# Transformer layer: three attention branches, gated merge, convolutional MLP, final norm

A Trainium2 kernel in Tile, and a series of changes to it. Each change is traced through the code, then its result is given.

The kernel streams weight pieces with DMAs from the sync queue and splits each into a high and a low F32R part on ScalarE and VectorE, so that three TensorE matmuls stand for one float32 product. The `filler` generator issues the projection and gate matmuls in order and yields their estimated times, which a loop adds up; tasks for the norm, the position bias, the gate sums and the four groups of attention heads are stepped in between when their time is due. PSUM banks are shared by tag (`s0`, `s1`, `pt`, `o`, and four `acc` slots), and weight parts rotate through six slots each, with four more each from the `mlp` pool later. After `drain(lambda: not tasks)` the `attn` pool is closed and the `mlp` pool takes its bytes for the convolutional MLP and the final norm. Dependencies between engines are tracked per tile, and the framework generates the waits.

## The kernel

This version passes the check below.

~~~python
from contextlib import ExitStack
import concourse.bass as bass
import concourse.tile as tile
from concourse import mybir
from concourse._compat import with_exitstack
F32 = mybir.dt.float32
F32R = mybir.dt.float32r
AF = mybir.ActivationFunctionType
OP = mybir.AluOpType
P = 128
S = 256
D = 1024
KD = D // P
HD = 64
FF = 2816
NF = FF // P
EPS = 1e-6
NEG = -1e30
SCALE = HD ** -0.5
NBUCKET = 32
ROWS = 384
RAW_BUFS = 5
HL_BUFS = 6
MORE_BUFS = 4
LEAD = 4
N_WARM = 7
N_FILL = 3
TAIL = 4
AT = dict(norm=3.0, positions=9.23, out0=26.0, out1=20.0, gates=18.2, sums=24.0,
          fours=(37.46, 53.0, 68.5, 83.5), mm=18.0)
DL = dict(pos=1.0, sq0=0.5, sq1=0.53, rs=1.0, row=1.0, q=1.98, g1=0.47, g2=0.64, s1=1.0, s2=1.43,
          s3=1.0, b=0.8, qk=1.9, half=2.0, ex=2.6, sc=1.3, fl=1.2, va=1.9, vh=0.9)
PAUSES = (9, 16)
def downs_after():
    out, d = [], 0
    for j in range(NF):
        if j >= 2 and j not in PAUSES:
            out.append(d)
            d += 1
        else:
            out.append(None)
    assert d == NF - TAIL
    return out
class Weights:
    def __init__(self, nc, pool, pieces, loaded):
        self.nc, self.pool, self.pieces = nc, pool, pieces
        self.raw, self.parts = dict(enumerate(pieces[:loaded])), {}
        self.steps = [(i, cs) for i, p in enumerate(pieces) for cs in self.spans(i, p.shape[1])]
        self.done = dict.fromkeys(("load", "hi", "lo"), 0)
        self.done["load"] = sum(i < loaded for i, _ in self.steps)
        self.shifted = set()
        self.more = None
    @staticmethod
    def spans(i, size):
        cuts = {0: (0, size // 4, size // 2, size), 1: (0, size // 2, size),
                2: (0, size // 2, size), 3: (0, size // 2, size)}.get(i, (0, size))
        return [slice(a, b) for a, b in zip(cuts, cuts[1:])]
    def count(self, kind):
        n = self.done[kind]
        return self.steps[n][0] if n < len(self.steps) else len(self.pieces)
    @property
    def n_hi(self):
        return self.count("hi")
    @property
    def n_lo(self):
        return self.count("lo")
    def part(self, i, name):
        if self.more is not None:
            pool, first = self.more
            if i >= first and (i - first) % (HL_BUFS + MORE_BUFS) >= HL_BUFS:
                return pool.tile([P, 1024], F32R, name=name, tag=name + "m", bufs=MORE_BUFS)
        t = self.pool.tile([P, 1024 + 64], F32R, name=name, tag=name, bufs=HL_BUFS)
        return t[:, 16:16 + 1024] if i in self.shifted else t[:, :1024]
    def step(self, kind):
        i, cs = self.steps[self.done[kind]]
        self.done[kind] += 1
        src = self.pieces[i]
        size = src.shape[1]
        if kind == "load":
            if cs.start == 0:
                t = self.pool.tile([P, 1024], F32, name="raw", tag="raw", bufs=RAW_BUFS)
                self.raw[i] = t[:, :size]
            self.nc.sync.dma_start(self.raw[i][:, cs], src[:, cs])
        elif kind == "hi":
            self.load_to(i + 1)
            if cs.start == 0:
                self.parts[i] = [self.part(i, "whi")[:, :size]]
            self.nc.scalar.activation(self.parts[i][0][:, cs], self.raw[i][:, cs], AF.Copy)
        else:
            while self.done["hi"] < self.done["lo"]:
                self.step("hi")
            if cs.start == 0:
                self.parts[i].append(self.part(i, "wlo")[:, :size])
            hi, lo = self.parts[i]
            self.nc.vector.tensor_sub(lo[:, cs], self.raw[i][:, cs], hi[:, cs].bitcast(F32))
            if cs.stop == size:
                self.raw.pop(i)
                self.load_to(i + 1 + RAW_BUFS)
    def load_to(self, n):
        while self.count("load") < min(n, len(self.pieces)):
            self.step("load")
    def hi_to(self, n):
        while self.n_hi < min(n, len(self.pieces)):
            self.step("hi")
    def prep_to(self, n):
        while self.n_lo < min(n, len(self.pieces)):
            self.step("lo")
    def use(self, i, lead=LEAD, ahead=0):
        self.prep_to(i + 1 + lead)
        self.hi_to(self.n_lo + ahead)
        return self.parts.pop(i)
@with_exitstack
def hybrid_kernel(ctx: ExitStack, tc: tile.TileContext, x, head, ln_f, w_main, w_v1, w_v2, table,
                  cols, out):
    nc = tc.nc
    PSUM = bass.MemoryType.PSUM
    ctx.enter_context(tc.manual_schedule())
    const = ctx.enter_context(tc.tile_pool(name="const", bufs=1))
    wpool = ctx.enter_context(tc.tile_pool(name="wpool", bufs=1))
    act = ctx.enter_context(tc.tile_pool(name="act", bufs=1))
    dram = ctx.enter_context(tc.tile_pool(name="dram", bufs=1, space=bass.MemoryType.DRAM))
    ps = ctx.enter_context(tc.tile_pool(name="ps", bufs=1, space=PSUM))
    def bank(tag, shape, bufs=1):
        return ps.tile([P, 512], F32, name=tag, tag=tag, bufs=bufs)[:, :shape]
    xt = act.tile([P, 2, D], F32, name="xt")
    G = act.tile([P, 3, 2, D], F32, name="G")
    def parts_T(offset):
        t = act.tile([P, 2 * KD * S + 48], F32R, name="oT", tag="oT", bufs=1)
        t = t[:, offset:offset + 2 * KD * S].rearrange("p (h k s) -> p h k s", h=2, s=S)
        return [t[:, 0], t[:, 1]]
    attn_ctx = ExitStack()
    at = attn_ctx.enter_context(tc.tile_pool(name="attn", bufs=1))
    main = [w_main[i] for i in range(w_main.shape[0])]
    v1 = [w_v1[:, i:min(i + 780, 2080)] for i in range(0, 2080, 780)]
    v2 = [w_v2[i] for i in range(w_v2.shape[0])]
    at.tile([P, 56], F32, name="pad3")
    begin = at.tile([P, 8 + 4 * 1536], F32, name="begin")
    at_start = begin[:, 0:KD + 512]
    gain1, begin = begin[:, 0:KD], begin[:, KD:].rearrange("p (i c) -> p i c", i=4)
    W = Weights(nc, wpool, [begin[:, i, S:S + 1024] for i in range(4)] + v1 + main[0:4] + v2
                + main[4:], 4)
    W.shifted = {*range(4), *range(7, 11), *range(15, 52)}
    nxt = [0]
    def piece(lead=LEAD):
        nxt[0] += 1
        return W.use(nxt[0] - 1, lead, 1)
    nc.scalar.preload_act_table_set("natural_log_exp_and_others")
    begin_flat = begin.rearrange("p i c -> p (i c)")
    x_at = [begin[:, k // 2, (k % 2) * 1280:(k % 2) * 1280 + S] for k in range(KD)]
    cuts = [0, 512, 1024, 1536] + [768 * i for i in range(3, 9)]
    nc.sync.dma_start(at_start, head[:, 0:KD + cuts[1]])
    for a, b in zip(cuts[1:], cuts[2:]):
        nc.sync.dma_start(begin_flat[:, a:b], head[:, KD + a:KD + b])
    cv = const.tile([P, 208], F32, name="cv")[:, :4 * 2 * NF + KD + 12]
    tab = const.tile([34, 12 + ROWS], F32, name="tab")
    const.tile([P, 48], F32, name="pad0")
    ln2 = cv[:, 8 * NF:8 * NF + KD]
    bfb, skb = (cv[:, a:b] for a, b in ((4 * 2 * NF + KD, 4 * 2 * NF + KD + 4),
                                        (4 * 2 * NF + KD + 4, 4 * 2 * NF + KD + 12)))
    relx, oneh = tab[:, 0:12], tab[:, 12:]
    W.load_to(5)
    nc.sync.dma_start(tab, table)
    W.load_to(7)
    for t in range(2):
        nc.sync.dma_start(xt[:, t, :], x[t * P:(t + 1) * P, :])
    nc.sync.dma_start(cv, cols)
    warm = const.tile([P, P], F32, name="warm")
    nc.vector.memset(warm, 0.0)
    wps = bank("s0", P)
    for i in range(N_WARM):
        nc.tensor.matmul(wps, warm, warm, start=True, stop=True)
    ident = const.tile([P, P], F32, name="ident")
    nc.gpsimd.memset(ident, 0.0)
    nc.gpsimd.affine_select(out=ident, in_=ident, pattern=[[-1, P]], compare_op=OP.not_equal,
                            fill=1.0, base=0, channel_multiplier=1)
    tri = const.tile([P, S], F32, name="tri")
    nc.gpsimd.memset(tri, 1.0)
    nc.gpsimd.affine_select(out=tri[:, 0:P], in_=tri[:, 0:P], pattern=[[1, P]],
                            compare_op=OP.is_ge, fill=0.0, base=0, channel_multiplier=-1)
    mask = const.tile([P, S], F32, name="mask")
    nc.gpsimd.memset(mask, 0.0)
    nc.gpsimd.affine_select(out=mask[:, P:S], in_=mask[:, P:S], pattern=[[-1, P]],
                            compare_op=OP.is_ge, fill=NEG, base=0, channel_multiplier=1)
    skn = const.tile([P, 16], F32, name="skn")[:, :8]
    nc.gpsimd.tensor_scalar(skn, skb, -1.0, None, op0=OP.mult)
    def qk_tiles(n, name):
        return at.tile([P, n, S], F32, name=name)
    def v_tiles(n, name):
        return [at.tile([P, n, 2, HD], F32, name=name + x) for x in "01"]
    qB, qA, qC = qk_tiles(2, "qB"), qk_tiles(2, "qA"), qk_tiles(4, "qC")
    kB, kA, kC = qk_tiles(2, "kB"), qk_tiles(2, "kA"), qk_tiles(1, "kC")
    vB, vA, vC = v_tiles(2, "vB"), v_tiles(2, "vA"), v_tiles(1, "vC")
    def mm3(o, lhs, rhs, start, stop, **kw):
        (lh, ll), (rh, rl) = lhs, rhs
        nc.tensor.matmul(o, lh, rh, start=start, stop=False, **kw)
        nc.tensor.matmul(o, ll, rh, start=False, stop=False, **kw)
        nc.tensor.matmul(o, lh, rl, start=False, stop=stop, **kw)
    def small(shape, name, bufs=2):
        return act.tile([P] + shape, F32, name=name, tag=name, bufs=bufs)
    def rstd_start(a, b, name):
        v = small(list(a.shape[1:]), name + "v")
        nc.vector.scalar_tensor_tensor(v, a, EPS, b, op0=OP.add, op1=OP.add)
        r = small(list(a.shape[1:]), name + "r")
        nc.scalar.activation(r, v, AF.Ln)
        nc.scalar.activation(r, r, AF.Exp, scale=-0.5)
        return v, r
    def rstd_end(v, r, name):
        shape = list(v.shape[1:])
        t = small(shape, name + "t")
        if shape == [1]:
            nc.vector.scalar_tensor_tensor(t, r, v, r, op0=OP.mult, op1=OP.mult)
        else:
            nc.vector.tensor_mul(t, r, r)
            nc.vector.tensor_mul(t, t, v)
        nc.vector.tensor_scalar(t, t, -0.5, 1.5, op0=OP.mult, op1=OP.add)
        r2 = small(shape, name + "q")
        nc.vector.tensor_mul(r2, r, t)
        return r2
    def rstd_of(a, b, name):
        return rstd_end(*rstd_start(a, b, name), name)
    def square_sum(junk, src, ss):
        nc.scalar.activation(junk, src, AF.Square, scale=D ** -0.5, accum_out=ss)
    def across(r, name, tag, bufs=1):
        diag = [const.tile([P, P], F32, name="diag", tag="diag", bufs=2) for _ in range(2)]
        for t in range(2):
            nc.vector.tensor_scalar(diag[t], ident, r[:, t:t + 1], None, op0=OP.mult)
        row = const.tile([P, S], F32, name=name)
        pr = []
        def mm():
            pr.append(bank(tag, S, bufs))
            for t in range(2):
                nc.tensor.matmul(pr[0][:, t * P:(t + 1) * P], tri[:, P:S], diag[t], start=True,
                                 stop=True)
        return row, mm, lambda: nc.scalar.activation(row, pr[0], AF.Copy)
    def split(hi, lo, src):
        nc.scalar.activation(hi, src, AF.Copy)
        nc.vector.tensor_sub(lo, src, hi.bitcast(F32))
    hT = [act.tile([P, KD, S], F32R, name=n, tag=n, bufs=1) for n in ("hThi", "hTlo")]
    def x_hi(k, on_vector=False):
        src, sc = x_at[k], gain1[:, k:k + 1]
        if on_vector:
            nc.vector.tensor_scalar(hT[0][:, k], src, sc, None, op0=OP.mult)
        else:
            nc.scalar.activation(hT[0][:, k], src, AF.Identity, scale=sc)
        return lambda: nc.vector.scalar_tensor_tensor(
            hT[1][:, k], src, sc, hT[0][:, k].bitcast(F32), op0=OP.mult, op1=OP.subtract)
    low = x_hi(0, True)
    W.step("hi")
    low()
    W.step("lo")
    W.step("hi")
    W.step("lo")
    for k in range(1, 8):
        low = x_hi(k, k == 1)
        W.step("hi")
        low()
        W.step("lo")
    rs = {}
    done = set()
    now = [0.0]
    tasks = []
    def spawn(task, when=0.0):
        tasks.append((when, task))
    def norm1():
        ss = small([2, 2], "ss")
        for t in range(2):
            for half in range(2):
                hs = slice(half * 512, (half + 1) * 512)
                square_sum(G[:, 1, t, hs], xt[:, t, hs], ss[:, t, half:half + 1])
            yield DL["sq%d" % t]
        v, r = rstd_start(ss[:, :, 0], ss[:, :, 1], "n")
        yield DL["rs"]
        rs[1] = rstd_end(v, r, "n")
        rs["row1"], mm, copy = across(rs[1], "row1", "s1")
        yield at_time("mm")
        mm()
        yield DL["row"]
        copy()
        done.add("row1")
    def at_time(name):
        return max(0.0, AT[name] - now[0])
    toepA = at.tile([P, 4, S], F32, name="toepA")
    toepC = G[:, 2].rearrange("p t (h s) -> p (t h) s", s=S)
    def positions():
        trow = bank("s0", ROWS)[0:12, :]
        nc.tensor.matmul(trow, relx, oneh, start=True, stop=True)
        yield DL["pos"]
        rowsb = G[0:12, 2, 0, 0:ROWS]
        nc.scalar.activation(rowsb, trow, AF.Copy)
        rowsd = dram.tile([12, ROWS], F32, name="rowsd")
        nc.gpsimd.dma_start(rowsd, rowsb)
        for h, n, dst in ((0, 4, toepA), (4, 8, toepC)):
            nc.gpsimd.dma_start(dst, bass.AP(tensor=rowsd.tensor, offset=rowsd.offset + h * ROWS,
                                             ap=[[1, P], [ROWS, n], [1, S]]))
    def qk_piece(accs, k0, nk, width):
        hi, lo = piece()
        hi = hi.rearrange("p (k c) -> p k c", k=nk)
        lo = lo.rearrange("p (k c) -> p k c", k=nk)
        for kk in range(nk):
            k = k0 + kk
            n = width // P
            order = [(b, i) for b in range(n) for i in range(3)]
            if nxt[0] == 1 and kk == 0:
                order = [(b, i) for b0 in range(0, n, 2) for i in range(3) for b in (b0, b0 + 1)]
            for b, i in order:
                cs = slice(b * P, (b + 1) * P)
                o = accs[b // 2][:, (b % 2) * S:(b % 2 + 1) * S]
                w, h = ((hi, 0), (hi, 1), (lo, 0))[i]
                first, last = k == 0 and b % 2 == 0 and i == 0, k == KD - 1 and i == 2
                nc.tensor.matmul(o, w[:, kk, cs], hT[h][:, k, :], start=first, stop=last,
                                 skip_group_check=True)
                yield 0.11
            if nxt[0] == 1 and kk == 0:
                for _ in range(N_FILL):
                    nc.tensor.matmul(wps, warm, warm, start=True, stop=True)
    def row_piece(accs, k0, nk):
        hi, lo = piece()
        hi = hi.rearrange("p (k c) -> p k c", k=nk)
        lo = lo.rearrange("p (k c) -> p k c", k=nk)
        width = hi.shape[2]
        for t in range(2):
            for kk in range(nk):
                k = k0 + kk
                ts = slice(t * P, (t + 1) * P)
                mm3(accs[t][:, :width], (hT[0][:, k, ts], hT[1][:, k, ts]),
                    (hi[:, kk, :], lo[:, kk, :]), k == 0, k == KD - 1)
                yield 3 * width / 2370.0
    def scaled(dst, acc, scale):
        n = dst.shape[1]
        r = rs["row1"][:, None, :].to_broadcast([P, n, S])
        nc.vector.scalar_tensor_tensor(dst, acc[:, :n * S].rearrange("p (b s) -> p b s", s=S),
                                       scale, r, op0=OP.mult, op1=OP.mult)
    def v_out(dst, acc, t):
        a = acc.rearrange("p (b e d) -> p b e d", e=2, d=HD)
        r = rs[1][:, t:t + 1]
        nc.scalar.activation(dst[t], a, AF.Identity, scale=r)
    def group_qk(q, k, name, later=None):
        accs = [bank("acc", 512, 4) if later is None else bank(tag, 512) for tag in ("pt", "o")]
        for i in range(4):
            yield from qk_piece(accs, 2 * i, 2, 512)
        def out():
            assert "row1" in done
            scaled(q[:, 0:2], accs[0], SCALE)
            yield DL["q"]
            if k is None:
                scaled(q[:, 2:4], accs[1], SCALE)
            else:
                scaled(k, accs[1], 1.0)
            done.add(name)
        spawn(out(), 0.0 if later is None else later)
    def group_kc():
        acc = bank("acc", 512, 4)
        yield from qk_piece([acc], 0, 8, P)
        def out():
            scaled(kC, acc, 1.0)
            done.add("kC")
            yield 0.0
        spawn(out())
    zf = small([2, 4], "zf", 1)
    def group_v1():
        accs = [bank("acc", 512, 4) for _ in range(2)]
        for i, n in ((0, 3), (3, 3), (6, 2)):
            yield from row_piece(accs, i, n)
        def logits():
            for t in range(2):
                nc.vector.scalar_tensor_tensor(zf[:, t, :], accs[t][:, 256:260], rs[1][:, t:t + 1],
                                               bfb, op0=OP.mult, op1=OP.add)
        def out():
            for t in range(2):
                v_out(vB, accs[t][:, 0:256], t)
            done.add("vB")
            yield 0.0
        spawn(fox(logits), AT["gates"])
        spawn(out(), AT["out1"])
    def group_v2():
        accs = [bank("acc", 512, 4) for _ in range(2)]
        for i in range(4):
            yield from row_piece(accs, 2 * i, 2)
        def out():
            for t in range(2):
                v_out(vA, accs[t][:, 0:256], t)
                v_out(vC, accs[t][:, 256:384], t)
            done.add("vA")
            yield 0.0
        spawn(out())
    foxb = G[:, 1].rearrange("p t c -> p (t c)")[:, 0:4 * ROWS].rearrange("p (h c) -> p h c", h=4)
    lf, cum = small([8], "lf", 1), small([16], "cum", 1)[:, :8]
    act.tile([P, 32], F32, name="pad1")
    def fox(logits):
        logits()
        z = zf.rearrange("p t h -> p (t h)")
        az, e, u, l, d = (small([8], n, 1) for n in ("az", "fe", "fu", "fl", "fd"))
        nc.vector.scalar_tensor_tensor(az, z, -1.0, z, op0=OP.mult, op1=OP.max)
        nc.scalar.activation(e, az, AF.Exp, scale=-1.0)
        pick = const.tile([8, 16], F32R, name="pick")[:, :4]
        nc.vector.scalar_tensor_tensor(pick, ident[0:8, 0:4], -1.0, ident[0:8, 4:8], op0=OP.mult,
                                       op1=OP.subtract)
        yield DL["g1"]
        nc.vector.tensor_scalar(u, e, 1.0, None, op0=OP.add)
        nc.scalar.activation(l, u, AF.Ln)
        nc.vector.scalar_tensor_tensor(d, u, -1.0, e, op0=OP.add, op1=OP.subtract)
        nc.vector.reciprocal(u, u)
        nc.vector.tensor_mul(d, d, u)
        yield DL["g2"]
        nc.vector.tensor_sub(l, l, d)
        nc.vector.scalar_tensor_tensor(lf, z, 0.0, l, op0=OP.min, op1=OP.subtract)
        yield at_time("sums")
        pc = bank("s0", 8)
        nc.tensor.matmul(pc[:, 0:4], tri[:, 0:P], lf[:, 0:4], start=True, stop=True)
        nc.tensor.matmul(pc[:, 4:8], tri[:, P:S], lf[:, 0:4], start=True, stop=False)
        nc.tensor.matmul(pc[:, 4:8], tri[:, 0:P], lf[:, 4:8], start=False, stop=True)
        yield DL["s1"]
        nc.vector.tensor_copy(cum, pc)
        parts = act.tile([P, 2, 2, 4], F32R, name="cumparts")
        c = cum.rearrange("p (t h) -> p t h", t=2)
        nc.vector.tensor_copy(parts[:, :, 0, :], c)
        nc.vector.tensor_sub(parts[:, :, 1, :], c, parts[:, :, 0, :].bitcast(F32))
        yield DL["s2"]
        pt = bank("s1", S)[0:8]
        for t in range(2):
            nc.tensor.transpose(pt[:, t * P:(t + 1) * P],
                                parts[:, t].rearrange("p a h -> p (a h)").bitcast(F32), ident)
        yield DL["s3"]
        rows = const.tile([8, S], F32R, name="cumrows")
        nc.vector.tensor_copy(rows, pt)
        yield DL["s3"]
        pn = [bank(tag, 512) for tag in ("s0", "s1")]
        for h in range(4):
            nc.tensor.matmul(pn[h // 2][:, h % 2 * S:h % 2 * S + S],
                             pick[:, h:h + 1].to_broadcast([8, P]), rows, start=True, stop=True)
        for h in range(4):
            yield DL["b"]
            p = pn[h // 2][:, (h % 2) * S:(h % 2 + 1) * S]
            nc.vector.scalar_tensor_tensor(foxb[:, h, 0:P], p[:, 0:P], cum[:, h:h + 1],
                                           mask[:, P:S], op0=OP.add, op1=OP.add)
            nc.vector.scalar_tensor_tensor(foxb[:, h, P:ROWS], p, cum[:, 4 + h:5 + h], mask,
                                           op0=OP.add, op1=OP.add)
        done.add("foxb")
    oT = parts_T(0)
    act.tile([P, 32], F32, name="pad2")
    def pair_of(p):
        if p < 2:
            hs = (2 * p, 2 * p + 1)
            bias = [(foxb[:, h, 0:P], foxb[:, h, P:ROWS]) for h in hs]
            return qB, p, kB, p, vB, p, bias, None
        if p < 4:
            p -= 2
            bias = [(toepA[:, h, P - 1::-1], toepA[:, h, ::-1]) for h in (2 * p, 2 * p + 1)]
            return qA, p, kA, p, vA, p, bias, None
        j = p - 4
        bias = [(toepC[:, h, P - 1::-1], toepC[:, h, ::-1]) for h in (j, j + 4)]
        return qC, j, kC, 0, vC, 0, bias, j
    def four(n):
        need = ({"B", "vB", "foxb"}, {"A", "vA"}, {"C", "kC"}, {"C", "kC"})[n]
        assert done >= need, n
        pairs = [pair_of(2 * n + i) for i in range(2)]
        sc = [bank(tag, ROWS) for tag in ("s0", "s1", "pt", "o")]
        for i, (q, qi, k, ki, *_) in enumerate(pairs):
            for lo, qs, m in ((0, slice(0, P), P), (P, slice(P, S), S)):
                for e in range(2):
                    h = slice(e * HD, (e + 1) * HD)
                    nc.tensor.matmul(sc[2 * i + e][:, lo:lo + m], q[h, qi, qs], k[h, ki, 0:m],
                                     start=True, stop=True)
        yield DL["qk"]
        L = at.tile([P, 4, ROWS], F32, name="L", tag="L", bufs=1)
        nm, sm, sd, r = (small([4, 2], x) for x in ("nm", "sm", "sd", "rs"))
        for i in range(2):
            bias, j = pairs[i][6:]
            hs = slice(2 * i, 2 * i + 2)
            for e in range(2):
                least = 3.0e38 if j is None else skn[:, j + 4 * e:j + 4 * e + 1]
                h = 2 * i + e
                for t, (lo, m) in enumerate(((0, P), (P, S))):
                    nc.vector.tensor_tensor_reduce(
                        out=L[:, h, lo:lo + m], in0=sc[h][:, lo:lo + m], in1=bias[e][t],
                        scale=-1.0, scalar=least, op0=OP.add, op1=OP.min,
                        accum_out=nm[:, h, t:t + 1])
            if j is not None:
                nc.vector.tensor_sub(sd[:, hs], nm[:, hs],
                                     skn[:, j:j + 5:4][:, :, None].to_broadcast([P, 2, 2]))
            for h in (2 * i, 2 * i + 1):
                for t, (lo, m) in enumerate(((0, P), (P, S))):
                    a = L[:, h, lo:lo + m]
                    nc.scalar.activation(a, a, AF.Exp, scale=-1.0, bias=nm[:, h, t:t + 1],
                                         accum_out=sm[:, h, t:t + 1])
            if j is not None:
                nc.scalar.activation(sd[:, hs], sd[:, hs], AF.Exp)
            yield DL["ex"] if i else DL["half"]
        done.update((2 * n, 2 * n + 1))
        for i in range(2):
            hs = slice(2 * i, 2 * i + 2)
            if pairs[i][7] is not None:
                nc.vector.tensor_add(sm[:, hs], sm[:, hs], sd[:, hs])
            nc.vector.reciprocal(r[:, hs], sm[:, hs])
            for h in (2 * i, 2 * i + 1):
                for t, (lo, m) in enumerate(((0, P), (P, S))):
                    a = L[:, h, lo:lo + m]
                    nc.vector.tensor_scalar(a, a, r[:, h, t:t + 1], None, op0=OP.mult)
            yield DL["sc"]
        pT = at.tile([P, 4, ROWS], F32, name="pT", tag="pT", bufs=1)
        pts = [bank(tag, ROWS) for tag in ("s0", "s1", "pt", "o")]
        for h in range(4):
            for i in range(3):
                nc.tensor.transpose(pts[h][:, i * P:(i + 1) * P], L[:, h, i * P:(i + 1) * P], ident)
        yield DL["fl"]
        for h in range(4):
            nc.scalar.activation(pT[:, h, :], pts[h], AF.Copy)
        yield DL["va"]
        kw = dict(skip_group_check=True)
        os = [bank(tag, S) for tag in ("s0", "s1")]
        for i, (*_, v, vi, _, _) in enumerate(pairs):
            for t, cs in ((0, slice(0, S)), (1, slice(P, S))):
                for e in range(2):
                    p = pT[:, 2 * i + e]
                    nc.tensor.matmul(os[i][e * HD:(e + 1) * HD, cs], v[t][:, vi, e, :],
                                     p[:, S:ROWS] if t else p[:, 0:S], start=t == 0, stop=t == 1,
                                     **kw)
        yield DL["vh"]
        for i in range(2):
            nc.scalar.activation(oT[0][:, 2 * n + i, :], os[i], AF.Copy)
        yield DL["vh"]
        for i in range(2):
            nc.vector.tensor_sub(oT[1][:, 2 * n + i, :], os[i],
                                 oT[0][:, 2 * n + i, :].bitcast(F32))
    def GT(br, half, b):
        return G[:, br, half, b * 512:(b + 1) * 512].rearrange("p (n s) -> p n s", s=S)
    def group_gates(br, half):
        accs = [bank("acc", 512, 4) for _ in range(2)]
        for i in range(4):
            yield from qk_piece(accs, 2 * i, 2, 512)
        assert br != 1 or {0, 1} <= done
        if br == 2:
            drain(lambda: {4, 5, 6, 7} <= done)
        for b in range(2):
            dst = GT(br, half, b)
            scaled(dst, accs[b], 1.0)
            if br == 2:
                nc.scalar.activation(dst, dst, AF.Sigmoid)
        if br == 2 and half == 0:
            for b in range(2):
                for t in range(2):
                    nc.scalar.activation(G[:, b, t, :], G[:, b, t, :], AF.Sigmoid)
    def filler():
        yield from group_qk(qB, kB, "B", AT["out0"])
        yield from group_v1()
        yield from group_qk(qA, kA, "A")
        yield from group_v2()
        yield from group_qk(qC, None, "C")
        yield from group_kc()
        for br in range(3):
            for half in range(2):
                yield from group_gates(br, half)
    def step():
        n = min(range(len(tasks)), key=lambda i: tasks[i][0])
        when, task = tasks.pop(n)
        try:
            tasks.append((max(when, now[0]) + next(task), task))
        except StopIteration:
            pass
    def drain(ready):
        while not ready():
            step()
    spawn(norm1(), AT["norm"])
    spawn(positions(), AT["positions"])
    for n, u in enumerate(AT["fours"]):
        spawn(four(n), u)
    for cost in filler():
        now[0] += cost
        while tasks and min(t[0] for t in tasks) <= now[0]:
            step()
    drain(lambda: not tasks)
    attn_ctx.close()
    ml = ctx.enter_context(tc.tile_pool(name="mlp", bufs=1))
    W.more = ml, W.n_hi
    lead = [LEAD]
    def piece(most=2):
        nxt[0] += 1
        W.prep_to(min(nxt[0] + lead[0], W.n_lo + most))
        lead[0] = min(lead[0] + most - 1, HL_BUFS + MORE_BUFS - 2)
        return W.use(nxt[0] - 1, 0)
    mT = [act.tile([P, KD, S], F32R, name=n, tag=n, bufs=1) for n in ("hThi", "hTlo")]
    def project(blk, k0, accs, nk, most):
        hi, lo = (p.rearrange("p (k c) -> p k c", k=2) for p in piece(most))
        for kk in range(2):
            k = k0 + kk
            for b in range(4):
                cs = slice(b * P, (b + 1) * P)
                o = accs[b // 2][:, (b % 2) * S:(b % 2 + 1) * S]
                for i, (w, h) in enumerate(((hi, 0), (hi, 1), (lo, 0))):
                    nc.tensor.matmul(o, w[:, kk, cs], oT[h][:, blk + k, :],
                                     start=k == 0 and b % 2 == 0 and i == 0,
                                     stop=k == nk - 1 and i == 2, skip_group_check=True)
    def merge(br, half, accs):
        for b in range(2):
            g, a = GT(br, half, b), accs[b].rearrange("p (n s) -> p n s", s=S)
            nc.vector.tensor_mul(g, g, a)
        if br:
            for b in range(2):
                m = GT(0, half, b)
                nc.vector.tensor_add(m, m, GT(br, half, b))
        if br == 2:
            for b in range(2):
                k = 4 * half + 2 * b
                split(mT[0][:, k:k + 2], mT[1][:, k:k + 2], GT(0, half, b))
    blk = 0
    for br, nk in ((0, 2), (1, 2), (2, 4)):
        for half in range(2):
            end = br == 2 and half == 1
            accs = [bank(tag, 512) if end else bank("acc", 512, 4) for tag in ("pt", "o")]
            for k0 in range(0, nk, 2):
                project(blk, k0, accs, nk, 0 if end and k0 > 0 else 1)
            merge(br, half, accs)
        blk += nk
    yo = [[bank("acc", 512, 4) for _ in range(2)] for _ in range(2)]
    def wo_mm(k, t, half, parts):
        ts = slice(t * P, (t + 1) * P)
        hs = slice(half * 512, (half + 1) * 512)
        hi, lo = parts
        mm3(yo[t][half], (mT[0][:, k, ts], mT[1][:, k, ts]),
            (hi[:, hs], lo[:, hs]), k == 0, k == KD - 1)
    for k in range(4):
        parts = piece(1 if k == 0 else 2)
        for t in range(2):
            for half in range(2):
                wo_mm(k, t, half, parts)
        if k == 1:
            nc.scalar.preload_act_table_set("natural_log_exp_and_others")
    W.prep_to(nxt[0] + 6)
    held = [piece(0) for _ in range(4)]
    h2T = parts_T(48)
    ss2 = small([2, 2], "ss2", 1)
    def residual(t, half):
        hs = slice(half * 512, (half + 1) * 512)
        nc.vector.tensor_add(xt[:, t, hs], xt[:, t, hs], yo[t][half])
    def squares(t, half):
        hs = slice(half * 512, (half + 1) * 512)
        square_sum(G[:, 2, t, hs], xt[:, t, hs], ss2[:, t, half:half + 1])
    def h2_T(t, g, tag):
        pt = bank(tag, 512)
        for i in range(4):
            k = 4 * g + i
            nc.tensor.transpose(pt[:, i * P:(i + 1) * P], xt[:, t, k * P:(k + 1) * P], ident)
        sl = (slice(None), slice(4 * g, 4 * g + 4), slice(t * P, (t + 1) * P))
        tmp = G[:, 1, t, g * 512:(g + 1) * 512].rearrange("p (i c) -> p i c", i=4)
        pt = pt.rearrange("p (i c) -> p i c", i=4)
        if (t, g) == blocks[-1]:
            for i in (0, 2):
                k = 4 * g + i
                nc.vector.tensor_mul(tmp[:, i:i + 2], pt[:, i:i + 2],
                                     ln2[:, k:k + 2, None].to_broadcast([P, 2, P]))
                nc.scalar.activation(h2T[0][:, k:k + 2, sl[2]], tmp[:, i:i + 2], AF.Copy)
        elif blocks.index((t, g)) in (0,):
            k = 4 * g
            nc.vector.tensor_mul(tmp, pt, ln2[:, k:k + 4, None].to_broadcast([P, 4, P]))
            nc.scalar.activation(h2T[0][sl], tmp, AF.Copy)
        else:
            for i in range(4):
                k = 4 * g + i
                nc.scalar.activation(tmp[:, i], pt[:, i], AF.Identity, scale=ln2[:, k:k + 1])
            nc.scalar.activation(h2T[0][sl], tmp, AF.Copy)
        return lambda: nc.vector.tensor_sub(h2T[1][sl], tmp, h2T[0][sl].bitcast(F32))
    blocks = ((0, 0), (1, 0), (0, 1), (1, 1))
    low = None
    for n, (t, half) in enumerate(blocks):
        for k in range(4, KD):
            wo_mm(k, t, half, held[k - 4])
            if n and k == (6 if n == 1 else 5):
                low = h2_T(*blocks[n - 1], "pt" if t else "o")
        residual(t, half)
        if n:
            low()
            squares(*blocks[n - 1])
        if n in (1, 2):
            W.prep_to(nxt[0] + 2 + n)
    lnf = ml.tile([P, D], F32, name="lnf")
    nc.gpsimd.dma_start(lnf, ln_f.to_broadcast([P, D]))
    zo = []
    mid = {}
    def up_banks(j):
        return [bank(tag, S) for tag in (("s0", "s1"), ("pt", "o"))[j % 2]]
    def down_mm(j, t, c0, c1, parts):
        ts = slice(t * P, (t + 1) * P)
        hi, lo = parts
        mm3(zo[t][c0 // 512][:, c0 % 512:c0 % 512 + c1 - c0],
            (mid[j][0][:, ts], mid[j][1][:, ts]), (hi[:, c0:c1], lo[:, c0:c1]),
            j == 0, j == NF - 1, skip_group_check=True)
    def down(j, parts):
        if not zo:
            zo.extend([bank("acc", 512, 4) for _ in range(2)] for _ in range(2))
        for t in range(2):
            for half in range(2):
                down_mm(j, t, half * 512, half * 512 + 512, parts)
    def up_mm(u, parts, k, some=(0, 1, 2)):
        hi, lo = (p[:, k * P:(k + 1) * P] for p in parts)
        for i in some:
            w, h = ((hi, 0), (lo, 0), (hi, 1))[i]
            nc.tensor.matmul(u, w, h2T[h][:, k, :], start=k == 0 and i == 0,
                             stop=k == KD - 1 and i == 2)
    def conv_of(u, f, name):
        v = ml.tile([P, S], F32, name="v", tag="v", bufs=4)
        nc.vector.tensor_mul(v, u, rs["row2"])
        y = ml.tile([P, S], F32, name=name, tag=name, bufs=3)
        w = [cv[:, i * 2 * NF + f:i * 2 * NF + f + 1] for i in range(4)]
        nc.scalar.activation(y, v, AF.Identity, scale=w[2], bias=w[3])
        ahead()
        nc.vector.scalar_tensor_tensor(y[:, 1:S], v[:, 0:S - 1], w[1], y[:, 1:S],
                                       op0=OP.mult, op1=OP.add)
        nc.vector.scalar_tensor_tensor(y[:, 2:S], v[:, 0:S - 2], w[0], y[:, 2:S],
                                       op0=OP.mult, op1=OP.add)
        return y
    def up(j, c, u):
        parts = piece(0)
        for k in range(KD):
            up_mm(u, parts, k)
    def up_first(u):
        parts = [piece(0), piece(0)]
        for c in range(2):
            for k in range(4):
                up_mm(u[c], parts[c], k)
            if c == 0:
                low = h2_T(*blocks[-1], "pt")
                low()
                squares(*blocks[-1])
        rs["row2"], *finish = across(rstd_of(ss2[:, :, 0], ss2[:, :, 1], "n"), "row2", "acc", 4)
        ahead()
        for some in ((0, 1), (2,)):
            for k in range(4, KD):
                up_mm(u[0], parts[0], k, some)
        for k in range(4, KD):
            up_mm(u[1], parts[1], k)
        for f in finish:
            f()
        ahead()
        nc.scalar.preload_act_table_set("silu_and_others")
    def ahead():
        n = HL_BUFS + MORE_BUFS - 2
        W.prep_to(min(nxt[0] + n - 1, W.n_lo + 1))
        W.hi_to(min(nxt[0] + n, W.n_hi + 1))
    places = [(0, 64)] * (TAIL + 2)
    def act_parts(j):
        i = j % len(places)
        return [ml.tile([P, S], F32R, name=n, tag=n, bufs=1) for n in ("ah%d" % i, "al%d" % i)]
    for r in (64, 0):
        for i, place in enumerate(places):
            for n, at_r in zip(("ah", "al"), place):
                if at_r == r:
                    ml.tile([P, S], F32R, name=n + str(i), tag=n + str(i), bufs=1)
        if r:
            ml.tile([P, 48], F32, name="gap")
    downs = downs_after()
    for j in range(NF):
        u = up_banks(j)
        if j == 0:
            up_first(u)
        else:
            up(j, 0, u[0])
        ya = conv_of(u[0], j, "ya")
        nc.scalar.activation(ya, ya, AF.Silu)
        if j:
            up(j, 1, u[1])
        yb = conv_of(u[1], j + NF, "yb")
        pr = ml.tile([P, S], F32, name="pr", tag="pr", bufs=3)
        nc.vector.tensor_mul(pr, ya, yb)
        hi, lo = act_parts(j)
        d = downs[j]
        if d is not None:
            parts = piece(0)
            ahead()
        nc.scalar.activation(hi, pr, AF.Copy)
        nc.vector.tensor_sub(lo, pr, hi.bitcast(F32))
        mid[j] = (hi, lo)
        if d is not None:
            down(d, parts)
    nc.scalar.preload_act_table_set("natural_log_exp_and_others")
    tail = [(j, piece(0)) for j in range(NF - TAIL, NF)]
    down_all = lambda t, c0, c1, some: [down_mm(j, t, c0, c1, p) for j, p in some]
    def normed(t, r, c0, c1, on_vector):
        o, g = xt[:, t, c0:c1], G[:, 1, t, c0:c1]
        if on_vector:
            nc.vector.tensor_scalar(o, g, r, None, op0=OP.mult)
        else:
            nc.scalar.activation(o, g, AF.Identity, scale=r)
        queue = nc.sync if on_vector or t == 0 else nc.scalar
        queue.dma_start(out[t * P:(t + 1) * P, c0:c1], o)
    sq, more = (small([2], n, 1) for n in ("ssf", "ssg"))
    def add(t, c0, c1, psum):
        nc.vector.tensor_add(xt[:, t, c0:c1], xt[:, t, c0:c1], psum)
    def scale(t, c0, c1):
        nc.vector.tensor_mul(G[:, 1, t, c0:c1], xt[:, t, c0:c1], lnf[:, c0:c1])
    def square(t, c0, c1, ss):
        square_sum(G[:, 2, t, c0:c1], xt[:, t, c0:c1], ss)
    for half in range(2):
        down_all(0, half * 512, half * 512 + 512, tail[:-1])
    ss = small([16], "ssh", 1)[:, 0:2]
    for half in range(2):
        c0, c1 = half * 512, half * 512 + 512
        down_all(0, c0, c1, tail[-1:])
        add(0, c0, c1, zo[0][half])
        square(0, c0, c1, ss[:, half:half + 1])
        scale(0, c0, c1)
    r0 = rstd_start(ss[:, 0:1], ss[:, 1:2], "f")
    down_all(1, 0, 512, tail)
    add(1, 0, 512, zo[1][0])
    square(1, 0, 512, sq[:, 0:1])
    scale(1, 0, 512)
    down_all(1, 512, 768, tail)
    add(1, 512, 768, zo[1][1][:, 0:256])
    square(1, 512, 768, sq[:, 1:2])
    add(1, 768, D, zo[1][1][:, 256:512])
    r0 = rstd_end(*r0, "f")
    rest = bank("s0", 256)
    for j, (hi, lo) in tail:
        mm3(rest, (mid[j][0][:, P:S], mid[j][1][:, P:S]), (hi[:, 768:], lo[:, 768:]),
            j == NF - TAIL, j == NF - 1)
    nc.vector.scalar_tensor_tensor(more[:, 0:1], sq[:, 0:1], EPS, sq[:, 1:2], op0=OP.add,
                                   op1=OP.add)
    normed(0, r0, 576, D, False)
    add(1, 768, D, rest)
    square(1, 768, D, more[:, 1:2])
    v, r = (small([1], n) for n in ("fv", "fr"))
    nc.scalar.activation(r, more[:, 1:2], AF.Ln, bias=more[:, 0:1])
    nc.scalar.activation(r, r, AF.Exp, scale=-0.5)
    normed(0, r0, 0, 576, True)
    scale(1, 512, D)
    nc.vector.tensor_add(v, more[:, 0:1], more[:, 1:2])
    r1 = rstd_end(v, r, "f")
    normed(1, r1, 0, 576, True)
    normed(1, r1, 576, D, False)
def _buckets(n):
    import numpy as np
    starts = list(range(17)) + [23, 32, 46, 64, 91, 128, 182]
    return np.searchsorted(np.array(starts), np.arange(n), side="right") - 1
def kernel(**inputs):
    import numpy as np
    import concourse.bacc as bacc
    from concourse.bass_utils import run_bass_kernel_spmd
    a = {k: np.asarray(v) for k, v in inputs.items()}
    w_in, w_up = a["w_in"][0], a["w_up"][0]
    def tiles(w, group):
        k, n = w.shape[0] // P, w.shape[1]
        t = w.reshape(k // group, group, P, n).transpose(0, 2, 1, 3)
        return t.reshape(k // group, P, group * n)
    heads_c = [h for j in range(4) for h in (j, j + 4)]
    perm_c = np.concatenate([np.arange(h * HD, (h + 1) * HD) for h in heads_c])
    xT, w0 = tiles(a["x"][0].T, 1), tiles(w_in[:, 768:1280], 2)
    head = [a["ln1"][0].reshape(KD, P).T]
    for i in range(4):
        head += [xT[2 * i], w0[i], xT[2 * i + 1]]
    main = [
        tiles(w_in[:, 0:512], 2),
        tiles(w_in[:, 1540 + perm_c], 2),
        tiles(w_in[:, 2052:2180], 8),
    ]
    for g0 in (3332, 2308, 4356):
        for half in range(2):
            main.append(tiles(w_in[:, g0 + 512 * half:g0 + 512 * (half + 1)], 2))
    for w in (a["w_pb"][0], a["w_pa"][0], a["w_pc"][0][perm_c]):
        for half in range(2):
            main.append(tiles(w[:, 512 * half:512 * (half + 1)], 2))
    main.append(tiles(a["w_o"][0], 1))
    down = tiles(a["w_down"][0], 1)
    for j, d in enumerate(downs_after()):
        main.append(tiles(w_up[:, j * P:(j + 1) * P], KD))
        main.append(tiles(w_up[:, FF + j * P:FF + (j + 1) * P], KD))
        if d is not None:
            main.append(down[d:d + 1])
    main.append(down[NF - TAIL:])
    dist = np.arange(ROWS) - (P - 1)
    table = np.zeros((34, 12 + ROWS), np.float32)
    table[0:NBUCKET, 0:12] = a["rel_bias"]
    b = _buckets(ROWS)[np.maximum(dist, 0)]
    table[b, 12 + np.arange(ROWS)] = 1.0
    table[32, 12:] = dist < 0
    table[33, 12:] = dist >= 128
    table[32, 0:12] = NEG
    table[33, 4:12] = NEG
    cw = a["conv_w"][0].reshape(3, 2 * NF, P)
    cols = np.concatenate([cw[0], cw[1], cw[2], a["conv_b"][0].reshape(2 * NF, P),
                           a["ln2"][0].reshape(KD, P)], 0).T
    cols = np.concatenate([cols, np.broadcast_to(a["b_f"], (P, 4)),
                           np.broadcast_to(a["sinks"], (P, 8))], 1)
    arrays = {
        "x": a["x"][0],
        "head": np.concatenate(head, 1),
        "ln_f": a["ln_f"][None],
        "w_main": np.concatenate(main, 0),
        "w_v1": tiles(w_in[:, 1280:1540], 8)[0],
        "w_v2": tiles(np.concatenate([w_in[:, 512:768], w_in[:, 2180:2308]], 1), 2),
        "table": table,
        "cols": cols,
    }
    arrays = {f"in_{k}": np.ascontiguousarray(v) for k, v in arrays.items()}
    nc = bacc.Bacc("TRN2", target_bir_lowering=False, num_devices=1)
    args = [nc.dram_tensor(k, v.shape, mybir.dt.from_np(v.dtype), kind="ExternalInput").ap()
            for k, v in arrays.items()]
    out = nc.dram_tensor("out_y", (S, D), F32, kind="ExternalOutput").ap()
    with tile.TileContext(nc) as tc:
        hybrid_kernel(tc, *args, out)
    r = run_bass_kernel_spmd(nc, [arrays], core_ids=[0])
    return r.results[0]["out_y"][None]
~~~

## The check

Each version is built for the chip and then run in the instruction-level simulator with its race detector on. The run must end, and the outputs must be finite and agree with the reference within bounds. A version can fail by a data race (a PSUM bank conflict among them), a semaphore race, a deadlock, NaN or inf, wrong values, a read of memory that it has not written, or a refusal by the build. The simulator fills memory that was never written with NaN and refuses most reads of bytes that still belong to an earlier tile. Tile gives a tile its slot at its first write; tiles of one tag take their slots in the order in which the code first writes them, while other ready work may be reordered; a deadlock over slots is found when the kernel is built.

## Change 1, to the kernel above

~~~diff
--- before.py
+++ after.py
@@ -164,7 +164,7 @@
     for t in range(2):
         nc.sync.dma_start(xt[:, t, :], x[t * P:(t + 1) * P, :])
     nc.sync.dma_start(cv, cols)
-    warm = const.tile([P, P], F32, name="warm")
+    warm = at.tile([P, P], F32, name="warm")
     nc.vector.memset(warm, 0.0)
     wps = bank("s0", P)
     for i in range(N_WARM):
@@ -173,11 +173,13 @@
     nc.gpsimd.memset(ident, 0.0)
     nc.gpsimd.affine_select(out=ident, in_=ident, pattern=[[-1, P]], compare_op=OP.not_equal,
                             fill=1.0, base=0, channel_multiplier=1)
-    tri = const.tile([P, S], F32, name="tri")
-    nc.gpsimd.memset(tri, 1.0)
-    nc.gpsimd.affine_select(out=tri[:, 0:P], in_=tri[:, 0:P], pattern=[[1, P]],
+    tri_f = at.tile([P, S], F32, name="tri_f")
+    nc.gpsimd.memset(tri_f, 1.0)
+    nc.gpsimd.affine_select(out=tri_f[:, 0:P], in_=tri_f[:, 0:P], pattern=[[1, P]],
                             compare_op=OP.is_ge, fill=0.0, base=0, channel_multiplier=-1)
-    mask = const.tile([P, S], F32, name="mask")
+    tri = const.tile([P, S], F32R, name="tri")
+    nc.gpsimd.tensor_copy(tri, tri_f)
+    mask = at.tile([P, S], F32, name="mask")
     nc.gpsimd.memset(mask, 0.0)
     nc.gpsimd.affine_select(out=mask[:, P:S], in_=mask[:, P:S], pattern=[[-1, P]],
                             compare_op=OP.is_ge, fill=NEG, base=0, channel_multiplier=1)
~~~

The change moves `warm` and `mask` into the `attn` pool, builds `tri` in a temporary `tri_f` there, and copies it into an F32R `tri` in `const`. Two things are to be checked: whether every read of `warm`, `mask` and `tri_f` comes before `attn_ctx.close()` gives up their bytes, and whether each matmul that reads `tri` pairs it with an operand of a dtype the build accepts.

`warm` is read by the `N_WARM` = 7 matmuls that follow its memset and by the `N_FILL` = 3 matmuls that `qk_piece` issues under `nxt[0] == 1 and kk == 0`, in the first weight piece. `tri_f` is read by its `affine_select` and by `nc.gpsimd.tensor_copy(tri, tri_f)`. `mask` is last read where `fox` writes `foxb`. `fox` is a task, and `drain(lambda: not tasks)` stands before `attn_ctx.close()`. All three tiles are finished with when their pool ends.

`tri` is now F32R and has two users, `across` and `fox`. `across` still makes `diag` with `const.tile([P, P], F32, name="diag", tag="diag", bufs=2)`, and `mm` passes `tri[:, P:S]` and `diag[t]` to one matmul. That pairs F32R with F32, and a matmul with a 32-bit float operand needs the same dtype on both sides.

The `pc` matmuls hold the same fault, F32R `tri` against F32 `lf`. They wait for `AT["sums"]` = 24.0, while `norm1` calls `mm()` at `AT["mm"]` = 18.0, so the build stops in `across`.

Verdict: the build refuses it.

Result: the version was refused by the build.

~~~text
AssertionError: matmul: lhsT has dtype dt.float32r and rhs dt.float32; when either input is float32 or float32r both must have the same dtype (the compiler back end fails NEFF generation with NCC_IBIR034 "Mixing of 32-bit and non-32-bit Matmult inputs not supported"); tensor_copy one operand into a tile of the other's dtype
  line 572, in hybrid_kernel: step()
  line 559, in step: tasks.append((max(when, now[0]) + next(task), task))
  line 278, in norm1: mm()
  line 234, in mm: nc.tensor.matmul(pr[0][:, t * P:(t + 1) * P], tri[:, P:S], diag[t], start=True,
~~~

## Change 2, to the kernel above

~~~diff
--- before.py
+++ after.py
@@ -404,13 +404,20 @@
         yield DL["g2"]
         nc.vector.tensor_sub(l, l, d)
         nc.vector.scalar_tensor_tensor(lf, z, 0.0, l, op0=OP.min, op1=OP.subtract)
+        lfp = act.tile([P, 2, 8], F32R, name="lfp")
+        lft = lf.rearrange("p (t h) -> p t h", t=2)
+        nc.vector.tensor_copy(lfp[:, :, 0:4], lft)
+        nc.vector.tensor_sub(lfp[:, :, 4:8], lft, lfp[:, :, 0:4].bitcast(F32))
         yield at_time("sums")
-        pc = bank("s0", 8)
-        nc.tensor.matmul(pc[:, 0:4], tri[:, 0:P], lf[:, 0:4], start=True, stop=True)
-        nc.tensor.matmul(pc[:, 4:8], tri[:, P:S], lf[:, 0:4], start=True, stop=False)
-        nc.tensor.matmul(pc[:, 4:8], tri[:, 0:P], lf[:, 4:8], start=False, stop=True)
+        pc = bank("s0", 16)
+        nc.tensor.matmul(pc[:, 0:8], tri[:, 0:P], lfp[:, 0], start=True, stop=True)
+        nc.tensor.matmul(pc[:, 8:16], tri[:, P:S], lfp[:, 0], start=True, stop=False)
+        nc.tensor.matmul(pc[:, 8:16], tri[:, 0:P], lfp[:, 1], start=False, stop=True)
         yield DL["s1"]
-        nc.vector.tensor_copy(cum, pc)
+        pc = pc.rearrange("p (t a h) -> p t a h", t=2, a=2)
+        sums = cum.rearrange("p (t h) -> p t h", t=2)
+        nc.vector.tensor_copy(sums, pc[:, :, 0])
+        nc.vector.tensor_add(sums, sums, pc[:, :, 1])
         parts = act.tile([P, 2, 2, 4], F32R, name="cumparts")
         c = cum.rearrange("p (t h) -> p t h", t=2)
         nc.vector.tensor_copy(parts[:, :, 0, :], c)
@@ -437,7 +444,7 @@
                                            op0=OP.add, op1=OP.add)
         done.add("foxb")
     oT = parts_T(0)
-    act.tile([P, 32], F32, name="pad2")
+    act.tile([P, 64], F32, name="pad2")
     def pair_of(p):
         if p < 2:
             hs = (2 * p, 2 * p + 1)
~~~

The change splits `lf` into high and low F32R parts in `lfp`, runs the three `fox` sums on both parts, adds the results into `cum`, and widens `pad2`. Two things are to be checked: whether `tri` and `lfp` form a dtype pair that the build accepts in one matmul, and whether the `start` flags leave both halves of `pc` holding complete sums.

`tri` is still `const.tile([P, S], F32, name="tri")`, filled by a memset and an `affine_select`. `norm1` uses it first, at 18.0, against `diag`, which is F32 too, and that pair agrees. `lfp` is `act.tile([P, 2, 8], F32R, name="lfp")`. After `yield at_time("sums")`, at 24.0, `fox` issues a matmul into `pc[:, 0:8]` with `tri[:, 0:P]` as lhsT and `lfp[:, 0]` as rhs. One side is F32 and the other F32R. Where either operand is of these types, both must have the same one, so the build refuses this call, the first of the three.

The flags are in order. Columns 0:8 are complete after one matmul. The next, with `start=True` on columns 8:16, clears written-bits over the whole bank but not data, as the Trainium skill's "PSUM — Partial Sum Buffer" states, so columns 0:8 keep their sums. The third adds into 8:16, whose bits the second has set. The sums would be whole, but the first matmul cannot be built.

Verdict: the build refuses it.

Result: the version was refused by the build.

~~~text
AssertionError: matmul: lhsT has dtype dt.float32 and rhs dt.float32r; when either input is float32 or float32r both must have the same dtype (the compiler back end fails NEFF generation with NCC_IBIR034 "Mixing of 32-bit and non-32-bit Matmult inputs not supported"); tensor_copy one operand into a tile of the other's dtype
  line 905, in kernel: hybrid_kernel(tc, *args, out)
  line 577, in hybrid_kernel: step()
  line 564, in step: tasks.append((max(when, now[0]) + next(task), task))
  line 413, in fox: nc.tensor.matmul(pc[:, 0:8], tri[:, 0:P], lfp[:, 0], start=True, stop=True)
~~~

## Change 3, to the kernel above

~~~diff
--- before.py
+++ after.py
@@ -173,11 +173,13 @@
     nc.gpsimd.memset(ident, 0.0)
     nc.gpsimd.affine_select(out=ident, in_=ident, pattern=[[-1, P]], compare_op=OP.not_equal,
                             fill=1.0, base=0, channel_multiplier=1)
-    tri = const.tile([P, S], F32, name="tri")
-    nc.gpsimd.memset(tri, 1.0)
-    nc.gpsimd.affine_select(out=tri[:, 0:P], in_=tri[:, 0:P], pattern=[[1, P]],
+    tri_f = at.tile([P, S], F32, name="tri_f")
+    nc.gpsimd.memset(tri_f, 1.0)
+    nc.gpsimd.affine_select(out=tri_f[:, 0:P], in_=tri_f[:, 0:P], pattern=[[1, P]],
                             compare_op=OP.is_ge, fill=0.0, base=0, channel_multiplier=-1)
-    mask = const.tile([P, S], F32, name="mask")
+    tri = const.tile([P, S], F32R, name="tri")
+    nc.gpsimd.tensor_copy(tri, tri_f)
+    mask = at.tile([P, S], F32, name="mask")
     nc.gpsimd.memset(mask, 0.0)
     nc.gpsimd.affine_select(out=mask[:, P:S], in_=mask[:, P:S], pattern=[[-1, P]],
                             compare_op=OP.is_ge, fill=NEG, base=0, channel_multiplier=1)
@@ -262,6 +264,7 @@
     def spawn(task, when=0.0):
         tasks.append((when, task))
     def norm1():
+        W.prep_to(7)
         ss = small([2, 2], "ss")
         for t in range(2):
             for half in range(2):
@@ -404,13 +407,20 @@
         yield DL["g2"]
         nc.vector.tensor_sub(l, l, d)
         nc.vector.scalar_tensor_tensor(lf, z, 0.0, l, op0=OP.min, op1=OP.subtract)
+        lfp = act.tile([P, 2, 8], F32R, name="lfp")
+        lft = lf.rearrange("p (t h) -> p t h", t=2)
+        nc.vector.tensor_copy(lfp[:, :, 0:4], lft)
+        nc.vector.tensor_sub(lfp[:, :, 4:8], lft, lfp[:, :, 0:4].bitcast(F32))
         yield at_time("sums")
-        pc = bank("s0", 8)
-        nc.tensor.matmul(pc[:, 0:4], tri[:, 0:P], lf[:, 0:4], start=True, stop=True)
-        nc.tensor.matmul(pc[:, 4:8], tri[:, P:S], lf[:, 0:4], start=True, stop=False)
-        nc.tensor.matmul(pc[:, 4:8], tri[:, 0:P], lf[:, 4:8], start=False, stop=True)
+        pc = bank("s0", 16)
+        nc.tensor.matmul(pc[:, 0:8], tri[:, 0:P], lfp[:, 0], start=True, stop=True)
+        nc.tensor.matmul(pc[:, 8:16], tri[:, P:S], lfp[:, 0], start=True, stop=False)
+        nc.tensor.matmul(pc[:, 8:16], tri[:, 0:P], lfp[:, 1], start=False, stop=True)
         yield DL["s1"]
-        nc.vector.tensor_copy(cum, pc)
+        pc = pc.rearrange("p (t a h) -> p t a h", t=2, a=2)
+        sums = cum.rearrange("p (t h) -> p t h", t=2)
+        nc.vector.tensor_copy(sums, pc[:, :, 0])
+        nc.vector.tensor_add(sums, sums, pc[:, :, 1])
         parts = act.tile([P, 2, 2, 4], F32R, name="cumparts")
         c = cum.rearrange("p (t h) -> p t h", t=2)
         nc.vector.tensor_copy(parts[:, :, 0, :], c)
@@ -437,7 +447,7 @@
                                            op0=OP.add, op1=OP.add)
         done.add("foxb")
     oT = parts_T(0)
-    act.tile([P, 32], F32, name="pad2")
+    act.tile([P, 64], F32, name="pad2")
     def pair_of(p):
         if p < 2:
             hs = (2 * p, 2 * p + 1)
~~~

The change makes `tri` an F32R copy of `tri_f`, moves `mask` to the `attn` pool, feeds the `fox` sums from F32R `lfp`, and calls `W.prep_to(7)` in `norm1`. Two things are to be checked: whether the early `prep_to` finds `whi` and `wlo` slots whose readers are already issued, and whether every matmul on `tri`, including that in `across`, has operands of compatible dtypes.

Pieces 0 to 3 are split before `filler` starts. `use(0)` runs `prep_to(5)`; `use(1)` runs `prep_to(6)` and `hi_to(7)`. `qk_piece` yields 0.11 for each of 24 matmuls, so piece 0 ends at 2.64 and `norm1`, due at 3.0, starts at 3.08 inside piece 1. There `prep_to(7)` has one step left, the low part of piece 6. It is the seventh `wlo` tile over `HL_BUFS` = 6 slots and takes the slot of piece 0, whose matmuls are all issued. The `whi` tile of piece 6 was made in `use(1)`, over piece 0 as well. The early call finds its slots.

`tri` is now an F32R copy of `tri_f`. In `fox` it meets `lfp`, which is F32R, and those three matmuls agree. `across` is untouched: `diag` is `const.tile([P, P], F32, name="diag", tag="diag", bufs=2)`, and `mm` multiplies `tri[:, P:S]` by `diag[t]`. That is F32R against F32, which one matmul may not mix. `norm1` calls `mm()` at 18.0, and the build refuses it there.

Verdict: the build refuses it.

Result: the version was refused by the build.

~~~text
AssertionError: matmul: lhsT has dtype dt.float32r and rhs dt.float32; when either input is float32 or float32r both must have the same dtype (the compiler back end fails NEFF generation with NCC_IBIR034 "Mixing of 32-bit and non-32-bit Matmult inputs not supported"); tensor_copy one operand into a tile of the other's dtype
  line 580, in hybrid_kernel: step()
  line 567, in step: tasks.append((max(when, now[0]) + next(task), task))
  line 279, in norm1: mm()
  line 234, in mm: nc.tensor.matmul(pr[0][:, t * P:(t + 1) * P], tri[:, P:S], diag[t], start=True,
~~~

## Change 4, to the kernel above

~~~diff
--- before.py
+++ after.py
@@ -152,19 +152,21 @@
     for a, b in zip(cuts[1:], cuts[2:]):
         nc.sync.dma_start(begin_flat[:, a:b], head[:, KD + a:KD + b])
     cv = const.tile([P, 208], F32, name="cv")[:, :4 * 2 * NF + KD + 12]
-    tab = const.tile([34, 12 + ROWS], F32, name="tab")
-    const.tile([P, 48], F32, name="pad0")
+    tab = at.tile([34, 12 + ROWS], F32, name="tab")
+    at.tile([P, 48], F32, name="pad4")
+    tab_r = at.tile([P, 4, ROWS], F32R, name="tab_r", tag="pT", bufs=1)
+    tab_r = tab_r.rearrange("p h c -> p (h c)")[0:34, 0:24 + ROWS]
+    const.tile([P, 64], F32, name="pad0")
     ln2 = cv[:, 8 * NF:8 * NF + KD]
     bfb, skb = (cv[:, a:b] for a, b in ((4 * 2 * NF + KD, 4 * 2 * NF + KD + 4),
                                         (4 * 2 * NF + KD + 4, 4 * 2 * NF + KD + 12)))
-    relx, oneh = tab[:, 0:12], tab[:, 12:]
     W.load_to(5)
     nc.sync.dma_start(tab, table)
     W.load_to(7)
     for t in range(2):
         nc.sync.dma_start(xt[:, t, :], x[t * P:(t + 1) * P, :])
     nc.sync.dma_start(cv, cols)
-    warm = const.tile([P, P], F32, name="warm")
+    warm = at.tile([P, P], F32, name="warm")
     nc.vector.memset(warm, 0.0)
     wps = bank("s0", P)
     for i in range(N_WARM):
@@ -173,14 +175,19 @@
     nc.gpsimd.memset(ident, 0.0)
     nc.gpsimd.affine_select(out=ident, in_=ident, pattern=[[-1, P]], compare_op=OP.not_equal,
                             fill=1.0, base=0, channel_multiplier=1)
-    tri = const.tile([P, S], F32, name="tri")
-    nc.gpsimd.memset(tri, 1.0)
-    nc.gpsimd.affine_select(out=tri[:, 0:P], in_=tri[:, 0:P], pattern=[[1, P]],
+    tri_f = at.tile([P, S], F32, name="tri_f")
+    nc.gpsimd.memset(tri_f, 1.0)
+    nc.gpsimd.affine_select(out=tri_f[:, 0:P], in_=tri_f[:, 0:P], pattern=[[1, P]],
                             compare_op=OP.is_ge, fill=0.0, base=0, channel_multiplier=-1)
-    mask = const.tile([P, S], F32, name="mask")
+    tri = const.tile([P, S], F32R, name="tri")
+    nc.gpsimd.tensor_copy(tri, tri_f)
+    mask = at.tile([P, S], F32, name="mask")
     nc.gpsimd.memset(mask, 0.0)
     nc.gpsimd.affine_select(out=mask[:, P:S], in_=mask[:, P:S], pattern=[[-1, P]],
                             compare_op=OP.is_ge, fill=NEG, base=0, channel_multiplier=1)
+    nc.gpsimd.tensor_copy(tab_r[:, 0:12], tab[:, 0:12])
+    nc.gpsimd.tensor_copy(tab_r[:, 24:], tab[:, 12:])
+    nc.gpsimd.tensor_sub(tab_r[:, 12:24], tab[:, 0:12], tab_r[:, 0:12].bitcast(F32))
     skn = const.tile([P, 16], F32, name="skn")[:, :8]
     nc.gpsimd.tensor_scalar(skn, skb, -1.0, None, op0=OP.mult)
     def qk_tiles(n, name):
@@ -221,16 +228,21 @@
     def square_sum(junk, src, ss):
         nc.scalar.activation(junk, src, AF.Square, scale=D ** -0.5, accum_out=ss)
     def across(r, name, tag, bufs=1):
-        diag = [const.tile([P, P], F32, name="diag", tag="diag", bufs=2) for _ in range(2)]
+        rh, rl = act.tile([P, 2], F32R, name="rh", tag="rh", bufs=1), small([2], "rl", 1)
+        nc.vector.tensor_copy(rh, r)
+        nc.vector.tensor_sub(rl, r, rh.bitcast(F32))
+        two = rh.bitcast(F32), rl
+        diag = [const.tile([P, S], F32R, name="diag", tag="diag", bufs=2) for _ in range(2)]
         for t in range(2):
-            nc.vector.tensor_scalar(diag[t], ident, r[:, t:t + 1], None, op0=OP.mult)
+            ts = slice(t * P, (t + 1) * P)
+            nc.vector.tensor_scalar(diag[0][:, ts], ident, two[0][:, t:t + 1], None, op0=OP.mult)
+            nc.scalar.activation(diag[1][:, ts], ident, AF.Copy, scale=two[1][:, t:t + 1])
         row = const.tile([P, S], F32, name=name)
         pr = []
         def mm():
             pr.append(bank(tag, S, bufs))
-            for t in range(2):
-                nc.tensor.matmul(pr[0][:, t * P:(t + 1) * P], tri[:, P:S], diag[t], start=True,
-                                 stop=True)
+            for i in range(2):
+                nc.tensor.matmul(pr[0], tri[:, P:S], diag[i], start=i == 0, stop=i == 1)
         return row, mm, lambda: nc.scalar.activation(row, pr[0], AF.Copy)
     def split(hi, lo, src):
         nc.scalar.activation(hi, src, AF.Copy)
@@ -262,6 +274,7 @@
     def spawn(task, when=0.0):
         tasks.append((when, task))
     def norm1():
+        W.prep_to(7)
         ss = small([2, 2], "ss")
         for t in range(2):
             for half in range(2):
@@ -283,7 +296,9 @@
     toepC = G[:, 2].rearrange("p t (h s) -> p (t h) s", s=S)
     def positions():
         trow = bank("s0", ROWS)[0:12, :]
-        nc.tensor.matmul(trow, relx, oneh, start=True, stop=True)
+        for i in range(2):
+            nc.tensor.matmul(trow, tab_r[:, 12 * i:12 * i + 12], tab_r[:, 24:], start=i == 0,
+                             stop=i == 1)
         yield DL["pos"]
         rowsb = G[0:12, 2, 0, 0:ROWS]
         nc.scalar.activation(rowsb, trow, AF.Copy)
@@ -404,13 +419,20 @@
         yield DL["g2"]
         nc.vector.tensor_sub(l, l, d)
         nc.vector.scalar_tensor_tensor(lf, z, 0.0, l, op0=OP.min, op1=OP.subtract)
+        lfp = act.tile([P, 2, 8], F32R, name="lfp")
+        lft = lf.rearrange("p (t h) -> p t h", t=2)
+        nc.vector.tensor_copy(lfp[:, :, 0:4], lft)
+        nc.vector.tensor_sub(lfp[:, :, 4:8], lft, lfp[:, :, 0:4].bitcast(F32))
         yield at_time("sums")
-        pc = bank("s0", 8)
-        nc.tensor.matmul(pc[:, 0:4], tri[:, 0:P], lf[:, 0:4], start=True, stop=True)
-        nc.tensor.matmul(pc[:, 4:8], tri[:, P:S], lf[:, 0:4], start=True, stop=False)
-        nc.tensor.matmul(pc[:, 4:8], tri[:, 0:P], lf[:, 4:8], start=False, stop=True)
+        pc = bank("s0", 16)
+        nc.tensor.matmul(pc[:, 0:8], tri[:, 0:P], lfp[:, 0], start=True, stop=True)
+        nc.tensor.matmul(pc[:, 8:16], tri[:, P:S], lfp[:, 0], start=True, stop=False)
+        nc.tensor.matmul(pc[:, 8:16], tri[:, 0:P], lfp[:, 1], start=False, stop=True)
         yield DL["s1"]
-        nc.vector.tensor_copy(cum, pc)
+        pc = pc.rearrange("p (t a h) -> p t a h", t=2, a=2)
+        sums = cum.rearrange("p (t h) -> p t h", t=2)
+        nc.vector.tensor_copy(sums, pc[:, :, 0])
+        nc.vector.tensor_add(sums, sums, pc[:, :, 1])
         parts = act.tile([P, 2, 2, 4], F32R, name="cumparts")
         c = cum.rearrange("p (t h) -> p t h", t=2)
         nc.vector.tensor_copy(parts[:, :, 0, :], c)
@@ -437,7 +459,7 @@
                                            op0=OP.add, op1=OP.add)
         done.add("foxb")
     oT = parts_T(0)
-    act.tile([P, 32], F32, name="pad2")
+    act.tile([P, 64], F32, name="pad2")
     def pair_of(p):
         if p < 2:
             hs = (2 * p, 2 * p + 1)
~~~

The change turns the `tri`, `diag`, `lfp` and position-table matmuls into F32R ones with split operands, moves several constants into the `attn` pool, and calls `W.prep_to(7)` in `norm1`. Two things are to be checked: whether `tab_r` is written and last read before `pT` takes their shared slot, and whether both operands of each converted matmul are F32R and written before use.

`tab_r` and `pT` share the tag `pT` with `bufs=1`, 1536 words each. Three gpsimd instructions write columns 0:12, 24:408 and 12:24 of `tab_r` on its 34 partitions, after the DMA that fills `tab`, so all 408 columns are written. Its last readers are the two matmuls of `positions`, due at 9.23. `pT` is first written in `four(0)`, due at 37.46. The slot passes on after those matmuls, and they wait for nothing in `four`.

`tri` is F32R, filled by `nc.gpsimd.tensor_copy(tri, tri_f)`. VectorE fills both 128-column halves of `diag[0]` and ScalarE both halves of `diag[1]`. Each is F32R and 256 wide, as `pr[0]` is, and `start=i == 0` lets the low part add to the high one. `lfp` is F32R, with columns 0:4 and 4:8 written for both `t`. `positions` multiplies two slices of `tab_r`. Every pair agrees.

`prep_to(7)` starts at 3.08 with six pieces split. The seventh `wlo` tile takes piece 0's slot, whose 24 matmuls were issued by 2.64. `tab`, `warm`, `tri_f` and `mask` are last read by calls that come before `attn_ctx.close()`.

Verdict: it passes the check.

Result: the version passed the check.

## Change 5, on top of change 4

~~~diff
--- before.py
+++ after.py
@@ -166,7 +166,7 @@
     for t in range(2):
         nc.sync.dma_start(xt[:, t, :], x[t * P:(t + 1) * P, :])
     nc.sync.dma_start(cv, cols)
-    warm = at.tile([P, P], F32, name="warm")
+    warm = const.tile([P, P], F32, name="warm")
     nc.vector.memset(warm, 0.0)
     wps = bank("s0", P)
     for i in range(N_WARM):
~~~

The change allocates `warm` from the `const` pool instead of the `attn` pool and leaves its memset and its readers as they were. Two things are to be checked: whether `const` with `warm` still fits in SBUF beside the `attn` pool and later the `mlp` pool, and whether every matmul into `wps` reads a `warm` that its memset has filled.

`warm` is 128 words, 512 bytes per partition. `const` gains them and `attn` loses them, so the attention phase needs as many bytes as in the version it starts from. `attn` now holds 63,488: 24,608 for `begin`, 13,312 for q and k, 5,120 for v, 12,288 for `pT` and `L`, 4,096 for `toepA`, and 4,064 for `tab`, `tri_f`, `mask` and the pads. `mlp` holds 62,656: 32,768 for extra weight slots, 4,096 each for `lnf` and `v`, 6,144 for `ya` and `yb`, 3,072 for `pr`, 12,288 for the `ah` and `al` tiles, and 192 for `gap`. The later phase is 832 bytes smaller than the attention phase, so both fit.

`nc.vector.memset(warm, 0.0)` fills all 128 by 128 elements before the seven `N_WARM` matmuls in the code, and they depend on it through the tile. The three `N_FILL` matmuls follow in the first weight piece. `warm` has its own tag in `const`, which stays open to the end, so no other tile takes its bytes. Both operands are the same F32 tile, and 128 columns match `wps`.

Verdict: it passes the check.

Result: the version passed the check.

## Change 6, on top of change 4

~~~diff
--- before.py
+++ after.py
@@ -175,13 +175,11 @@
     nc.gpsimd.memset(ident, 0.0)
     nc.gpsimd.affine_select(out=ident, in_=ident, pattern=[[-1, P]], compare_op=OP.not_equal,
                             fill=1.0, base=0, channel_multiplier=1)
-    tri_f = at.tile([P, S], F32, name="tri_f")
-    nc.gpsimd.memset(tri_f, 1.0)
-    nc.gpsimd.affine_select(out=tri_f[:, 0:P], in_=tri_f[:, 0:P], pattern=[[1, P]],
+    tri = const.tile([P, S], F32, name="tri")
+    nc.gpsimd.memset(tri, 1.0)
+    nc.gpsimd.affine_select(out=tri[:, 0:P], in_=tri[:, 0:P], pattern=[[1, P]],
                             compare_op=OP.is_ge, fill=0.0, base=0, channel_multiplier=-1)
-    tri = const.tile([P, S], F32R, name="tri")
-    nc.gpsimd.tensor_copy(tri, tri_f)
-    mask = at.tile([P, S], F32, name="mask")
+    mask = const.tile([P, S], F32, name="mask")
     nc.gpsimd.memset(mask, 0.0)
     nc.gpsimd.affine_select(out=mask[:, P:S], in_=mask[:, P:S], pattern=[[-1, P]],
                             compare_op=OP.is_ge, fill=NEG, base=0, channel_multiplier=1)
~~~

The change builds `tri` directly as an F32 tile in `const`, drops `tri_f` and its copy, and returns `mask` to `const`. Two things are to be checked: whether `const`, with `mask` in it, fits in SBUF beside the other pools, and whether the matmuls that pair `tri` with `diag` and `lfp` have operand dtypes the build accepts.

Per partition, `const` gains 1024 bytes for `mask`, while `tri` stays at 1024. `attn` loses `tri_f` and `mask`, 2048 bytes, and the attention phase shrinks by 1024. `attn` then holds 61,952 bytes. `mlp` holds 62,656: 32,768 for extra weight slots, 8,192 for `lnf` and `v`, 6,144 for `ya` and `yb`, 3,072 for `pr`, 12,288 for the `ah` and `al` tiles, and 192 for `gap`. The later phase exceeds the attention phase by 704 bytes and stays 320 below what the version it starts from needed. The pools fit.

`tri` is now F32. `across` still makes both `diag` tiles as `const.tile([P, S], F32R, name="diag", tag="diag", bufs=2)`, and `mm` issues `nc.tensor.matmul(pr[0], tri[:, P:S], diag[i], ...)`. The lhsT is F32 and the rhs F32R, which one matmul may not mix.

The `pc` matmuls of `fox` pair F32 `tri` with F32R `lfp`, a second fault of the same kind. They are issued at 24.0, while `norm1` calls `mm()` at 18.0, so the build stops in `across` with `i` = 0.

Verdict: the build refuses it.

Result: the version was refused by the build.

~~~text
AssertionError: matmul: lhsT has dtype dt.float32 and rhs dt.float32r; when either input is float32 or float32r both must have the same dtype (the compiler back end fails NEFF generation with NCC_IBIR034 "Mixing of 32-bit and non-32-bit Matmult inputs not supported"); tensor_copy one operand into a tile of the other's dtype
  line 590, in hybrid_kernel: step()
  line 577, in step: tasks.append((max(when, now[0]) + next(task), task))
  line 287, in norm1: mm()
  line 243, in mm: nc.tensor.matmul(pr[0], tri[:, P:S], diag[i], start=i == 0, stop=i == 1)
~~~
